# Two-layer model with five gated attention branches and a final RMS norm

A Trainium2 kernel in Tile, and a series of changes to it. Each change is traced through the code, then its result is given.

The kernel runs two layers over 512 tokens of width 1024. Each layer normalises `xs`, projects it with weights split into high and low parts, runs five attention branches, merges them through gates into `lv.acc`, and applies `out_proj` with a residual. The tensor engine accumulates in PSUM banks of three tags (`pj` 3, `S` 2, `T` 3), while the scalar and vector engines evacuate, exponentiate, gate and split. Python generators are interleaved by `weave`, which fixes the order of the code: attention of one branch is placed beside projections of the next. Slots of the tags `raw`, `whi`, `wlo`, `st`, `v`, `Z` and of the PSUM tags are handed out in that order, and the framework derives the semaphores from tile accesses.

## The inputs

The reference program's inputs, by name, type and shape:

~~~text
x: float32 [1, 512, 1024]
mem: float32 [1, 256, 1024]
positions: int32 [1, 512]
norm_g: float32 [2, 1024]
w_in: float32 [2, 1024, 9396]
kv_norm: float32 [2, 128]
w_uk: float32 [2, 128, 256]
w_uv: float32 [2, 128, 256]
fox_bias: float32 [2, 4]
nsa_pe_k: float32 [2, 32, 64]
nsa_pe_v: float32 [2, 32, 64]
nsa_wc1_k: float32 [2, 2048, 128]
nsa_wc2_k: float32 [2, 128, 64]
nsa_wc1_v: float32 [2, 2048, 128]
nsa_wc2_v: float32 [2, 128, 64]
mem_norm: float32 [2, 1024]
w_mem_kv: float32 [2, 1024, 512]
w_branch: float32 [2, 5, 256, 1024]
w_out: float32 [2, 1024, 1024]
final_norm: float32 [1024]
~~~

## The kernel

This version passes the check below. Parts that the changes do not touch are left out, as marked.

~~~python
from contextlib import ExitStack, nullcontext
from types import SimpleNamespace
import numpy as np
import concourse.bass as bass
import concourse.tile as tile
from concourse import mybir
from concourse._compat import with_exitstack
F32 = mybir.dt.float32
F32R = mybir.dt.float32r
BF16 = mybir.dt.bfloat16
I32 = mybir.dt.int32
AF = mybir.ActivationFunctionType
OP = mybir.AluOpType
AX = mybir.AxisListType
PSUM = bass.MemoryType.PSUM
L = 2
D = 1024
T = 512
KT = 8
NB = 4
NM = 256
EPS = 1e-6
NEG = -1e30
REPL = -3e38
NST = 23
IN_LAYOUT = (
    ('dsa_q', 256), ('dsa_ckv', 128), ('idx_q', 128), ('idx_k', 32), ('idx_w', 4), ('dsa_z', 256),
    ('fox_q', 256), ('fox_k', 256), ('fox_v', 256), ('fox_f', 4), ('fox_z', 256),
    ('sb_q', 256), ('sb_k', 256), ('sb_v', 256), ('sb_z', 256),
    ('nsa_q', 256), ('nsa_kc', 64), ('nsa_vc', 64), ('nsa_ks', 64), ('nsa_vs', 64),
    ('nsa_kw', 64), ('nsa_vw', 64), ('nsa_g', 12), ('nsa_z', 256),
    ('mem_q', 256), ('mem_z', 256), ('merge', 5120),
)
OFF = {}
# ... lines 35 to 38 left out
FOXF, IDX_W, GATES = 96, 100, 104
# ... lines 40 to 42 left out
    def c(name, idx):
        return OFF[name] + np.asarray(idx)
# ... lines 45 to 68 left out
PAIRS = [('v2', 'iq'), ('k1', 'k2')]
# ... lines 70 to 74 left out
VTOK = ['sb_v', 'fox_v']
CH = {}
# ... lines 77 to 82 left out
NCH = len(CH)
V_NG, V_MG, V_KV, V_FB, V_PK, V_PV, V_L = 0, 8, 16, 17, 18, 34, 50
V_FIN = 2 * V_L
V_INV, V_OQ, V_OK, V_BD = (V_FIN + i for i in range(8, 12))
V_N = V_BD + 12
# ... lines 88 to 96 left out
        def cols(idx):
            o = np.zeros((KT, 128, 128), f)
            ok = idx >= 0
            o[:, :, ok] = w3[:, :, idx[ok]]
            return o.transpose(1, 0, 2)
# ... lines 102 to 165 left out
def trunk(ctx: ExitStack, tc: tile.TileContext, xt, memt, pos, wall, small, vec, ca, cb, out, dbg=None):
    nc = tc.nc
    dep_info = mybir.DependencyInfo(mybir.DependencyClass.NoSync, mybir.DependencyReason.DATA)
    def after(ins, *earlier):
        for e in earlier:
            if e is not None:
                tc.add_manual_dep(ins.ins, e.ins.name, dep_info, reason="issue order")
    def pool(name, bufs=1, **kw):
        return ctx.enter_context(tc.tile_pool(name=name, bufs=bufs, **kw))
# ... lines 175 to 182 left out
    def slot(name, dt=F32, shape=(128, 512)):
        return st.tile(list(shape), dt, name=name, tag="st")
    def bank(name, tag, shape=(128, 512)):
        return ps.tile(list(shape), F32, name=name, tag=tag, bufs={"pj": 3, "S": 2, "T": 3}[tag])
    xs = big.tile([128, KT, T], F32, name="x0", tag="xa")
    posi = slot("posi", I32)
    VEC = const.tile([128, V_N], F32, name="VEC")
# ... lines 190 to 194 left out
    CA = const.tile([128, 896], F32, name="CA")
    nc.sync.dma_start(CA, ca)
    ident = CA[:, 0:128]
    MB = CA[:, 128:640]
# ... lines 199 to 201 left out
    def vcol(c, n=1):
        return VEC[:, c:c + n]
    ones1 = const.tile([128, 1], F32, name="ones1")
    nc.vector.memset(ones1, 1.0)
    identb = const.tile([128, 128], BF16, name="identb")
    sbm = const.tile([128, 256], BF16, name="sbm")
    ntri = const.tile([128, 128], F32R, name="ntri")
    nones = const.tile([128, 128], F32R, name="nones")
    def cast_constants():
        cbs = st.tile([128, 512], F32, name="cbs", tag="st")
        nc.sync.dma_start(cbs, cb[:, 0:512])
        nc.scalar.activation(identb, ident, AF.Copy)
        nc.scalar.activation(sbm, cbs[:, 0:256], AF.Copy)
        nc.scalar.activation(ntri, cbs[:, 256:384], AF.Copy)
        nc.scalar.activation(nones, cbs[:, 384:512], AF.Copy)
    def mm(out_, lhsT, rhs, start, stop, **kw):
        return nc.tensor.matmul(out_, lhsT, rhs, start=start, stop=stop, **kw)
    def mm3(out_, whi, wlo, rhi, rlo, start, stop):
        mm(out_, whi, rhi, start, False)
        mm(out_, whi, rlo, False, False)
        return mm(out_, wlo, rhi, False, stop)
    def split(raw, hi, lo, scale=None):
        if scale is None:
            nc.scalar.activation(hi, raw, AF.Copy)
            nc.vector.tensor_sub(lo, raw, hi.bitcast(F32))
        else:
            nc.scalar.activation(hi, raw, AF.Copy, scale=scale)
            nc.vector.scalar_tensor_tensor(lo, raw, scale, hi.bitcast(F32), op0=OP.mult, op1=OP.subtract)
    def load(l, key, half):
        with early():
            r = wts.tile([128, 1024], F32, name="wraw", tag="raw", bufs=2)
            nc.sync.dma_start(r, wall[l, CH[key], :, 1024 * half:1024 * half + 1024])
        return r
    def wload(l, key, half):
        r = load(l, key, half)
        with early():
            hi = wts.tile([128, 1024], F32R, name="whi", tag="whi", bufs=3)
            lo = wts.tile([128, 1024], F32R, name="wlo", tag="wlo", bufs=3)
            split(r, hi, lo)
        return hi, lo
    prio = [3000]
    def early():
        return tc.high_priority(offset=prio[0]) if prio[0] else nullcontext()
    def rsqrt4(ss, n, cols):
        v = sm.tile([128, 4], F32, name="rs_v")[:, :cols]
        nc.vector.tensor_scalar(v, ss, 1.0 / n, EPS, op0=OP.mult, op1=OP.add)
        a = sm.tile([128, 4], I32, name="rs_a")[:, :cols]
        nc.vector.tensor_scalar(a, v.bitcast(I32), 1, None, op0=OP.logical_shift_right)
        b = sm.tile([128, 4], I32, name="rs_b")[:, :cols]
        nc.vector.tensor_scalar(b, a, -1.0, 1597463007.0, op0=OP.mult, op1=OP.add)
        y = b.bitcast(F32)
        for _ in range(3):
            t1 = sm.tile([128, 4], F32, name="rs_t")[:, :cols]
            nc.vector.scalar_tensor_tensor(t1, y, -0.5, y, op0=OP.mult, op1=OP.mult)
            t2 = sm.tile([128, 4], F32, name="rs_u")[:, :cols]
            nc.vector.tensor_mul(t2, t1, v)
            y2 = sm.tile([128, 4], F32, name="rs_y")[:, :cols]
            nc.vector.scalar_tensor_tensor(y2, t2, 1.5, y, op0=OP.add, op1=OP.mult)
            y = y2
        return y
    def rowb(cols_ap, n):
        p = bank("rowb", "T")
        for i in range(n):
            nc.tensor.transpose(p[:, 128 * i:128 * i + 128], cols_ap[:, i:i + 1].to_broadcast([128, 128]), ident)
        return p
    def sumsq(tiles, n):
        p = bank("ssq", "T")[:, :4]
        last = None
        for k, sq in enumerate(tiles):
            for i in range(n):
                m = mm(p[:, i:i + 1], sq[:, 128 * i:128 * i + 128], ones1, last is None, k == len(tiles) - 1, skip_group_check=True)
                after(m, last)
                last = m
        return p[:, :n]
# ... lines 276 to 285 left out
    def rows_sb(p, n, name):
        r = slot(name)[:, :n]
        nc.scalar.activation(r, p[:, :n], AF.Copy)
        return r
    def rotary_tables():
        posf = slot("posf")
        nc.vector.tensor_copy(posf, posi)
        TWO_PI = 6.283185307179586
# ... lines 294 to 296 left out
        MAGIC = 12582912.0
# ... lines 298 to 308 left out
        tabs.cosQ = const.tile([128, T], F32, name="cosQ")
        tabs.sinQ = const.tile([128, T], F32, name="sinQ")
        tabs.rot = dr.tile([128, 2, T], F32, name="rot")
# ... lines 312 to 315 left out
    def memory_rows():
        rmem = const.tile([128, NM], F32, name="rmem")
        memp = [slot("memx", shape=(128, 2, NM)) for _ in range(4)]
        for j in range(4):
            nc.sync.dma_start(memp[j], memt[:, 2 * j:2 * j + 2])
        y = rsqrt4(sumsq([squares([memp[k // 2][:, k % 2] for k in range(KT)])], 2), D, 2)
        nc.scalar.activation(rmem, rowb(y, 2)[:, :NM], AF.Copy)
        tabs.rmem = rmem
        yield
    state = {"tanh": [], "ln": [], "set": None, "set2": None, "lnphase": False}
    def lnexp(*a, **k):
        i = nc.scalar.activation(*a, **k)
        after(i, state["set"])
        state["ln"].append(i)
        return i
    def tanh(*a, **k):
        i = nc.scalar.activation(*a, **k)
        after(i, state["set2"])
        state["tanh"].append(i)
        return i
    def ln_phase():
        s1 = nc.scalar.preload_act_table_set("natural_log_exp_and_others")
        after(s1, *state["tanh"])
        state.update(tanh=[], ln=[], set=s1, set2=None, lnphase=True)
    def tanh_phase():
        s2 = nc.scalar.preload_act_table_set("exp_and_others")
        after(s2, *state["ln"])
        state.update(set2=s2, lnphase=False)
    def gate(o, x):
        if state["lnphase"]:
            lnexp(o, x, AF.Exp, scale=-1.0)
            lnexp(o, o, AF.Ln, bias=ones1)
            lnexp(o, o, AF.Exp, scale=-1.0)
            return 2.0, OP.mult
        tanh(o, x, AF.Tanh, scale=0.5)
        return 1.0, OP.add
    def gated(out_, x, y):
        g = wk.tile([128, T], F32, name="G", tag="G", bufs=3)[:x.shape[0], :x.shape[1]]
        c, op = gate(g, x)
        nc.vector.scalar_tensor_tensor(out_, g, c, y, op0=op, op1=OP.mult)
    def rope(p):
        sw = slot("sw")
        for r in range(0, 128, 64):
            a, b = slice(r, r + 32), slice(r + 32, r + 64)
            nc.scalar.activation(sw[a], p[b], AF.Copy)
            nc.scalar.activation(sw[b], p[a], AF.Copy)
        t1 = slot("rt1")
        nc.vector.tensor_mul(t1, p, tabs.cosQ)
        nc.vector.tensor_mul(sw, sw, tabs.sinQ)
        nc.vector.tensor_add(t1, t1, sw)
        return t1
# ... lines 367 to 376 left out
    lower, upper = slice(0, 64), slice(64, 128)
    def low(o, raw, hi, scale):
        if scale is None:
            nc.vector.tensor_sub(o, raw, f32(hi))
        else:
            nc.vector.scalar_tensor_tensor(o, raw, scale, f32(hi), op0=OP.mult, op1=OP.subtract)
    def q_stack(r, scale=0.125):
        res = []
        for a, b in ((lower, upper), (upper, lower)):
            s = slot("Qs", F32R)
            nc.scalar.activation(s[a], r[a], AF.Copy, scale=scale)
            low(s[b], r[a], s[a], scale)
            res.append(s)
        return res
    def k_stack(r, outs, kl):
        for s, a, b in ((outs[0], lower, upper), (outs[1], upper, lower)):
            nc.scalar.activation(s[a], r[a], AF.Copy)
            nc.scalar.activation(s[b], r[a], AF.Copy)
            low(kl[a], r[a], s[a], None)
    def shared_k(r, a):
# ... lines 397 to 403 left out
        return s, kl
    def hl(raw, scale=None, n=T):
        hi = slot("hi", F32R)[:, :n]
        lo = slot("lo", F32R)[:, :n]
        split(raw, hi, lo, scale)
        return hi, lo
    def qk(out_, Q, Ks, Kl, e, qs, ks, stop=True):
        r = slice(64 * e, 64 * e + 64)
        a = mm(out_, Q[:, qs], Ks[:, ks], True, False)
        b = mm(out_, Q[r, qs], Kl[r, ks], False, stop)
        return a, b
    def proj(w, hh, n=T):
        whi, wlo = w
        p = bank("pj", "pj")[:, :n]
        for k in range(KT):
            mm3(p, whi[:, 128 * k:128 * k + 128], wlo[:, 128 * k:128 * k + 128], hh[0][:, k], hh[1][:, k], k == 0, k == KT - 1)
        return p
    def proj_tok(l, key, hh, ntok, o):
        w = [wload(l, key, 0), wload(l, key, 1)]
        for t in range(ntok):
            p = bank("pj", "pj")[:, :256]
            for k in range(KT):
                hi, lo = w[k // 4]
                c = slice(256 * (k % 4), 256 * (k % 4) + 256)
                ts = slice(128 * t, 128 * t + 128)
                mm(p, hh[0][:, k, ts], hi[:, c], k == 0, False)
                mm(p, hh[1][:, k, ts], hi[:, c], False, False)
                mm(p, hh[0][:, k, ts], lo[:, c], False, k == KT - 1)
            evac(o[:, t], p)
            yield
    cnt = [0]
    def evac(o, i):
        cnt[0] += 1
        if cnt[0] % 2:
            nc.scalar.activation(o, i, AF.Copy)
        else:
            nc.vector.tensor_copy(o, i)
    def softmax_p(S, n, mask, sums):
        P = wk.tile([128, T], F32, name="P", tag="P", bufs=3)[:, :n]
        nm = sm.tile([128, 1], F32, name="nm", bufs=6)
        nc.vector.tensor_tensor_reduce(P, S, mask, -1.0, 3e38, OP.add, OP.min, nm)
        nc.scalar.activation(P, P, AF.Exp, bias=nm, scale=-1.0, accum_out=sums)
        return P
    def transposed(P, nblk):
        pt = bank("pt", "T")
        for j in range(nblk):
            nc.tensor.transpose(pt[:, 128 * j:128 * j + 128], P[:, 128 * j:128 * j + 128], ident)
        o = wk.tile([128, T], F32, name="PT", tag="PT", bufs=3)[:, :128 * nblk]
        evac(o, pt[:, :128 * nblk])
        return o
    def pv(Y, pr, e, V, PT, nblk, last):
        for j in range(nblk):
            m = mm(Y[64 * e:64 * e + 64, pr], V(j), PT[:, 128 * j:128 * j + 128], j == 0, j == nblk - 1)
            if j == 0 and last.get(e) is not None:
                after(m, last[e])
        last[e] = m
    def causal_block(i, heads, sums, mask, V, res):
        n = 128 * (i + 1)
        Y, last = None, {}
        for h in range(4):
            S = bank("S", "S")
            heads(h, i, S[:, :max(n, 256)], slice(128 * i, 128 * i + 128), slice(0, max(n, 256)))
            P = softmax_p(S[:, :n], n, mask, sums[:, h:h + 1])
            PT = transposed(P, i + 1)
            if Y is None:
                Y = bank("Y", "T", (128, 2, 128))
# ... lines 470 to 473 left out
    def inv_sums(sums, n):
        r = sm.tile([128, 16], F32, name="rsum", bufs=3)[:, :n]
        nc.vector.tensor_scalar(r, sums, 1e-30, None, op0=OP.max)
        nc.vector.reciprocal(r, r)
        return r
    def head_rows(r, gate=None):
        rb_ = sm.tile([128, 4, 64], F32, name="rb_", bufs=1)
# ... lines 481 to 489 left out
    def finish_y(y, i, Yhl):
        c = slice(128 * i, 128 * i + 128)
        split(y, Yhl[0][:, :, c], Yhl[1][:, :, c])
    def y_tiles():
        a = wk.tile([128, 2, T], F32R, name="yhi", tag="yhi", bufs=2)
        b = wk.tile([128, 2, T], F32R, name="ylo", tag="ylo", bufs=2)
        return a, b
    def yt(name, bufs=2):
        return sm.tile([128, 2, 128], F32, name=name, bufs=bufs)
    def gated_y(i, Y, r, Z, Yhl):
        rows = head_rows(r)
        g = yt("g")
        nc.vector.tensor_mul(g, rows, Z[:, :, 128 * i:128 * i + 128])
        y = yt("y")
        nc.vector.tensor_mul(y, Y, g)
        finish_y(y, i, Yhl)
    xspill = dr.tile([128, KT, T], F32, name="xspill")
    tabs = SimpleNamespace()
    def run(gen):
        for _ in gen:
            pass
    def weave(*gens):
        live = [[0.0, 1.0 / n, k, g] for k, (g, n) in enumerate(gens)]
        while live:
            w = min(live, key=lambda x: (x[0], x[2]))
            w[0] += w[1]
            if next(w[3], "end") == "end":
                live.remove(w)
    def chain(*gens):
        for g in gens:
            yield from g
    def layer(l, xs, ssq):
        vo = l * V_L
        lv = SimpleNamespace()
        def norm():
            lv.wsm = wk.tile([128, 704], F32, name="wsm", tag="wsm", bufs=1)
            nc.sync.dma_start(lv.wsm, small[l])
            rb = rows_sb(rowb(rsqrt4(ssq, D, 4), 4), T, "rb")
            h_hi = big.tile([128, KT, T], F32R, name="h_hi", tag="hhi")
            h_lo = big.tile([128, KT, T], F32R, name="h_lo", tag="hlo")
            for k in range(KT):
                hr = slot("hr")
                nc.vector.scalar_tensor_tensor(hr, xs[:, k], vcol(vo + V_NG + k), rb, op0=OP.mult, op1=OP.mult)
                split(hr, h_hi[:, k], h_lo[:, k])
            lv.hh = (h_hi, h_lo)
        def pj(key, half=0):
            return proj(wload(l, key, half), lv.hh)
        def silu2(key, res):
            Z = wk.tile([128, 2, T], F32, name="Z", tag="Z", bufs=2)
            res.append(Z)
            for p in range(2):
                z = pj((key, 0), p)
                gated(Z[:, p], z, z)
                yield
        def merge(b, Yhl, first=False, last=False):
            for half in range(2):
                wb = wload(l, f'wb{b}', half)
                for m in range(4 * half, 4 * half + 4):
                    gp = pj(('merge', b, 2 * (m // 2)), m % 2)
                    G = wk.tile([128, T], F32, name="G", tag="G", bufs=3)
                    gc, gop = gate(G, gp)
                    p = bank("pj", "pj")
                    for k in range(2):
                        c = slice(512 * k + 128 * (m % 4), 512 * k + 128 * (m % 4) + 128)
                        mm3(p, wb[0][:, c], wb[1][:, c], Yhl[0][:, k], Yhl[1][:, k], k == 0, k == 1)
                    acc = lv.acc[:, m]
                    if first:
                        nc.vector.scalar_tensor_tensor(acc, G, gc, p, op0=gop, op1=OP.mult)
                    else:
                        pr = wk.tile([128, T], F32, name="prod", tag="prod", bufs=2)
                        nc.vector.scalar_tensor_tensor(pr, G, gc, p, op0=gop, op1=OP.mult)
                        nc.vector.tensor_add(acc, acc, pr)
                    if last:
                        g = slot("g_hi", F32R), slot("g_lo", F32R)
                        split(acc, *g)
                        lv.g.append(g)
                    yield
        def small_proj():
# ... lines 568 to 570 left out
            for k, o in enumerate((cosI, sinI)):
                nc.sync.dma_start(o, bass.AP(tensor=rot.tensor, offset=rot[0:1, k].offset, ap=[[0, 4], [64 * T, 2], [4 * T, 16], [1, T]]))
            p = pj('v2')
            lv.v2 = slot("v2")
            nc.scalar.activation(lv.v2, p, AF.Copy)
            yield
            iq = slot("iq")
            nc.scalar.activation(iq, pj('v2', 1), AF.Copy)
            lv.smt = sm.tile([128, NB, 32], F32, name="smt", bufs=1)
            pt = bank("smt_p", "T")
            for i in range(NB):
                nc.tensor.transpose(pt[:, 32 * i:32 * i + 32], lv.v2[fr, 128 * i:128 * i + 128], ident[fr, fr])
            nc.vector.tensor_copy(lv.smt, pt[:, :128].rearrange("p (i c) -> p i c", c=32))
            lv.wI = sm.tile([128, NB, 4], F32, name="wI", bufs=1)
# ... lines 585 to 601 left out
            a = {i: wk.tile([128, 128 * (i + 1)], F32, name=f"score{i}", tag=f"score{i}", bufs=1) for i in range(1, NB)}
            for h in range(4):
# ... lines 604 to 608 left out
                for i in range(1, NB):
                    n = 128 * (i + 1)
                    S = bank("S", "S")[:, :n]
# ... lines 612 to 614 left out
                    else:
                        R = wk.tile([128, T], F32, name="R", tag="P", bufs=3)[:, :n]
                        nc.scalar.activation(R, S, AF.Relu)
                        nc.vector.scalar_tensor_tensor(a[i], R, lv.wI[:, i, h:h + 1], a[i], op0=OP.mult, op1=OP.add)
                yield
            for i in range(1, NB):
                nc.vector.tensor_add(a[i][:, 128 * i:], a[i][:, 128 * i:], tri)
            lv.work = a
            lv.sel_mask = [tri]
        fr = slice(96, 128)
        def forget_gates():
            u = slot("fu")
            nc.vector.tensor_scalar(u[fr], lv.v2[fr], VEC[fr, vo + V_FB:vo + V_FB + 1], None, op0=OP.add)
            fe = slot("fe")
            nc.scalar.activation(fe[fr], u[fr], AF.Abs)
            lnexp(fe[fr], fe[fr], AF.Exp, scale=-1.0)
            lnexp(fe[fr], fe[fr], AF.Ln, bias=ones1[fr])
            nc.vector.scalar_tensor_tensor(u[fr], u[fr], 0.0, fe[fr], op0=OP.min, op1=OP.subtract)
            nc.vector.memset(fe[fr], 1.0)
            nc.vector.tensor_tensor_scan(lv.v2[fr], fe[fr], u[fr], 0.0, OP.mult, OP.add)
        def forget_rows():
            chi = slot("chi", F32R)
            clo = slot("clo", F32R)
            split(lv.v2[fr], chi[fr], clo[fr])
            cbt = slot("cbt")
            nc.sync.dma_start(cbt[fr], cb[fr, 512:1024])
            sel = slot("sel", F32R)
            nc.scalar.activation(sel[fr], cbt[fr], AF.Copy)
            lv.FE = []
            for k, oc in ((0, V_OQ), (2, V_OK)):
                p = bank("fox_e", "pj")
                mm(p, sel[fr, 128 * k:128 * k + 128], chi[fr], True, False)
                mm(p, sel[fr, 128 * k + 128:128 * k + 256], clo[fr], False, True)
                e_ = slot("FE", F32R)
                nc.vector.tensor_scalar(e_, p, vcol(oc), None, op0=OP.add)
                lv.FE.append(e_)
        def topk():
            for r in range(16):
                for i in range(1, NB):
                    m8 = sm.tile([128, 8], F32, name="m8", bufs=4)
                    nc.vector.max(m8, lv.work[i])
                    nc.vector.match_replace(lv.work[i], m8, lv.work[i], REPL)
                    yield
            for i in range(1, NB):
                nc.vector.tensor_scalar(lv.work[i], lv.work[i], -2e38, NEG, op0=OP.is_ge, op1=OP.mult)
                lv.sel_mask.append(lv.work[i])
                yield
        def qk_pair(qkey, pr, Q, K, Kl):
            Q += q_stack(pj((qkey, pr)))
            yield
            p = pj((qkey, pr), 1)
            kk = [slot("Ks", F32R) for _ in range(3)]
            k_stack(p, kk, kk[2])
            K += kk[:2]
            Kl.append(kk[2])
            yield
        def sb_pair(pr):
            yield from qk_pair('sb_q', pr, lv.QC, lv.KC, lv.KlC)
        def sb_v():
            lv.VC = wk.tile([128, NB, 256], F32, name="VC", tag="v", bufs=1)
            yield from proj_tok(l, 'sb_v', lv.hh, NB, lv.VC)
        def sb_attn(pr):
            SPW = [512, 384, 256, 256]
            if pr == 0:
                sp = big.tile([128, 6, T], F32R, name="sp", tag="xa")
                lv.SP = [[sp[:, 2 * min(j, 2) + s, 256 * (j == 3):256 * (j == 3) + SPW[j]] for s in range(2)] for j in range(4)]
                for s in range(2):
                    nc.vector.memset(f32(lv.SP[3][s][:, 0:128]), 0.0)
            SP = lv.SP
            Y = None
            for e in range(2):
                h = 2 * pr + e
                r = slice(64 * e, 64 * e + 64)
                for j in (3, 2, 1, 0):
                    n = SPW[j]
                    q0 = T - n
                    w = T - 128 * j
                    z = bank("sbz", "S" if j % 2 else "T")[:, :n]
                    ks = slice(128 * j, 128 * j + 128)
                    mm(z, lv.KC[h][:, ks], lv.QC[h][:, q0:], True, False)
                    mm(z, lv.KlC[pr][r, ks], lv.QC[h][r, q0:], False, False)
                    mw = n - w + 128
                    mm(z[:, :mw], identb, sbm[:, 256 - mw:], False, True)
                    zw = z[:, n - w:]
                    t = wk.tile([128, T], F32, name="sp_t", tag="P", bufs=3)[:, :w]
                    nc.scalar.activation(t, zw, AF.Abs)
                    lnexp(t, t, AF.Exp, scale=-1.0)
                    lnexp(t, t, AF.Ln, bias=ones1)
                    nc.vector.scalar_tensor_tensor(t, zw, 0.0, t, op0=OP.max, op1=OP.add)
                    shi, slo = (x[:, n - w:] for x in SP[j])
                    nc.vector.tensor_copy(shi, t)
                    nc.vector.tensor_sub(slo, t, f32(shi))
                    for jj in range(3, j - 1, -1):
                        nn = SPW[jj]
                        lhs = ntri if jj == j else nones
                        for s in range(2):
                            mm(z[:, n - nn:], lhs, SP[jj][s], False, jj == j and s == 1,
                               skip_group_check=True)
                    a = wk.tile([128, T], F32, name="sb_a", tag="PT", bufs=3)[:, :w]
                    lnexp(a, zw, AF.Exp)
                    if Y is None:
                        Y = bank("Yc", "T")
                    mm(Y[64 * e:64 * e + 64, 128 * j:], lv.VC[:, j, 64 * h:64 * h + 64], a, j == 3, j == 0, skip_group_check=True)
                    yield
            if pr == 0:
                lv.YC = y_tiles()
            y = slot("yC")
            nc.vector.tensor_mul(y, Y, lv.ZC[0][:, pr])
            split(y, lv.YC[0][:, pr], lv.YC[1][:, pr])
        def dsa_proj():
            p = pj('ckv')
            ck = slot("ck")
            nc.scalar.activation(ck, p, AF.Copy)
            csq = slot("csq")
            nc.scalar.activation(csq, ck, AF.Square)
            yield
            y = rsqrt4(sumsq([csq], 4), 128, 4)
            lv.QA, lv.KA, lv.KlA = [], [], []
            for pr in range(2):
                lv.QA += q_stack(rope(pj(('dsa_q', 0), pr)))
                yield
            rows = rowb(y, 4)
            nc.vector.scalar_tensor_tensor(ck, ck, vcol(vo + V_KV), rows, op0=OP.mult, op1=OP.mult)
            ch, cl = hl(ck)
            yield
            uhi = wts.tile([128, 512], F32R, name="uhi", tag="whi", bufs=3)
            ulo = wts.tile([128, 512], F32R, name="ulo", tag="wlo", bufs=3)
            split(lv.wsm[:, 0:512], uhi, ulo)
            for pr in range(2):
                p = bank("pj", "pj")
                c = slice(128 * pr, 128 * pr + 128)
                mm3(p, uhi[:, c], ulo[:, c], ch, cl, True, True)
                kk = [slot("Ks", F32R) for _ in range(3)]
                k_stack(rope(p), kk, kk[2])
                lv.KA += kk[:2]
                lv.KlA.append(kk[2])
            lv.VA = wk.tile([128, NB, 256], F32, name="VA", tag="v", bufs=1)
            for t in range(NB):
                p = bank("pj", "pj")[:, :256]
                ts = slice(128 * t, 128 * t + 128)
                mm(p, ch[:, ts], uhi[:, 256:], True, False)
                mm(p, cl[:, ts], uhi[:, 256:], False, False)
                mm(p, ch[:, ts], ulo[:, 256:], False, True)
                evac(lv.VA[:, t], p)
            yield
        def dsa_attn():
            lv.YA = y_tiles()
            for i in range(NB):
                sums = sm.tile([128, 4], F32, name="sumsA", bufs=3)
                res = []
                yield from causal_block(i, lambda h, i_, o, qs, ks: qk(o, lv.QA[h], lv.KA[h], lv.KlA[h // 2], h % 2, qs, ks), sums,
                                        lv.sel_mask[i], lambda h, j: lv.VA[:, j, 64 * h:64 * h + 64], res)
                gated_y(i, res[0], inv_sums(sums, 4), lv.ZA[0], lv.YA)
            if dbg is not None:
                dump(nc, dbg, l, 0, lv.YA)
        def nsa_proj():
            kr = rope(pj('k1'))
            yield
            XK = slot("XK")
            XV = slot("XV")
            for X, src in ((XK, kr), (XV, lv.v2)):
                nc.scalar.activation(X[0:64], src[0:64], AF.Copy)
                nc.scalar.activation(X[64:128, 0:T - 1], src[0:64, 1:T], AF.Copy)
            lv.KS = shared_k(kr, upper)
            xbs = []
            for X, pc in ((XK, V_PK), (XV, V_PV)):
                xb = slot("xb", shape=(128, 16, 32))
                nc.vector.memset(xb[:, :, 31:32], 0.0)
                src = bass.AP(tensor=X.tensor, offset=X.offset, ap=[X.ap[0], [2, 16], [16, 31]])
                nc.vector.tensor_add(xb[:, :, 0:31], src, vcol(vo + pc, 16)[:, :, None].to_broadcast([128, 16, 31]))
                xbs.append(xb)
            lv.KW = shared_k(rope(pj('k1', 1)), lower)
            yield
            p = pj('ckv', 1)
            vraw = slot("vraw")
            nc.scalar.activation(vraw, p, AF.Copy)
            hid = bank("hid", "pj")[0:64, :128]
            for c, key in enumerate(('wc1k', 'wc1v')):
                for half in range(2):
                    r = load(l, key, half)
                    for m in range(8):
                        mm(hid[32 * c:32 * c + 32], xbs[c][:, 8 * half + m], r[:, 128 * m:128 * m + 128],
                           half == 0 and m == 0, half == 1 and m == 7)
            ht = sm.tile([64, 128], F32, name="ht", bufs=1)
            gated(ht, hid, hid)
            yield
            pt = bank("vt", "T")
            for j in range(NB):
                nc.tensor.transpose(pt[:, 128 * j:128 * j + 128], vraw[:, 128 * j:128 * j + 128], ident)
            lv.VSW = slot("VSW")
            nc.vector.tensor_copy(lv.VSW, pt)
            qr = [rope(pj(('nsa_q', 0)))]
            lv.QD = q_stack(qr[0])
            yield
            hp = bank("hidT", "T")[:, :64]
            nc.tensor.transpose(hp, ht, ident[0:64, 0:64])
            hT = sm.tile([128, 32 * 5], F32, name="hT", bufs=1)
            nc.scalar.activation(hT[:, 0:32], hp[:, 0:32], AF.Copy, scale=0.5)
            nc.vector.tensor_scalar(hT[:, 32:160].rearrange("p (r n) -> p r n", n=32), hp[:, None, 32:64].to_broadcast([128, 4, 32]),
                                    0.5, None, op0=OP.mult)
            qr.append(rope(pj(('nsa_q', 0), 1)))
            lv.QD += q_stack(qr[1])
            yield
            kcb = []
            kp = bank("kcp", "T")[:, :32]
            mm(kp, lv.wsm[:, 512:640], hT[:, 0:32], True, True)
            for pr in range(2):
                kb = sm.tile([128, 4, 32], F32, name=f"kcb{pr}", bufs=1)
# ... lines 823 to 827 left out
            vcb = sm.tile([128, 4, 64], F32, name="vcb", bufs=1)
# ... lines 829 to 832 left out
            ST = slot("ST")
# ... lines 834 to 840 left out
            mx = sm.tile([128, 16], F32, name="mx", bufs=1)
# ... lines 842 to 846 left out
            csum = sm.tile([128, 16], F32, name="csum", bufs=1)
            nc.vector.tensor_reduce(csum, lcf, AX.X, OP.add)
            rc = inv_sums(csum, 16)
            lv.gt = sm.tile([128, NB, 12], F32, name="gt", bufs=1)
            gc, gop = gate(lv.gt, lv.smt[:, :, GATES - 96:GATES - 84])
            nc.vector.tensor_scalar(lv.gt, lv.gt, gc, 0.5, op0=gop, op1=OP.mult)
            rg = sm.tile([128, NB, 4], F32, name="rg", bufs=1)
# ... lines 854 to 859 left out
            PC = slot("PC")
# ... lines 861 to 863 left out
        def nsa_attn():
            lv.YD = y_tiles()
            for i in range(NB):
                parts = []
                for b, (Kk, vo_) in enumerate(((lv.KS, 0), (lv.KW, 64))):
                    sums = sm.tile([128, 4], F32, name="sumsD", bufs=4)
                    res = []
                    yield from causal_block(i, lambda h, i_, o, qs, ks: qk(o, lv.QD[h], Kk[0], Kk[1], h % 2, qs, ks), sums,
                                            MB[:, 384 - 128 * i:], lambda h, j: lv.VSW[:, 128 * j + vo_:128 * j + vo_ + 64], res)
                    rows = head_rows(inv_sums(sums, 4), lv.gt[:, i, 4 + 4 * b:8 + 4 * b])
                    rs_ = yt("rs_", 1)
                    nc.scalar.activation(rs_, rows, AF.Copy)
                    o_ = yt("od")
                    nc.vector.tensor_mul(o_, res[0], rs_)
                    parts.append(o_)
                c = slice(128 * i, 128 * i + 128)
                oc = bank("oc", "T", (128, 2, 128))
                for pr in range(2):
                    mm(oc[:, pr], lv.vcb[:, 128 * pr:128 * pr + 128], lv.PC[:, c], True, True)
                nc.vector.tensor_add(parts[0], parts[0], parts[1])
                nc.vector.tensor_add(parts[0], parts[0], oc)
                y = yt("y")
                nc.vector.tensor_mul(y, parts[0], lv.ZD[0][:, :, c])
                finish_y(y, i, lv.YD)
            if dbg is not None:
                dump(nc, dbg, l, 3, lv.YD)
        def fox_proj():
            lv.QB, lv.KB, lv.KlB = [], [], []
            for pr in range(2):
                yield from qk_pair('fox_q', pr, lv.QB, lv.KB, lv.KlB)
            lv.VB = wk.tile([128, NB, 256], F32, name="VB", tag="v", bufs=1)
            yield from proj_tok(l, 'fox_v', lv.hh, NB, lv.VB)
            forget_rows()
        def fox_s(h, i, o, qs, ks):
            qk(o, lv.QB[h], lv.KB[h], lv.KlB[h // 2], h % 2, qs, ks, stop=False)
            mm(o, lv.FE[0][32 * h:32 * h + 4, qs], lv.FE[1][32 * h:32 * h + 4, ks], False, True)
        def fox_attn():
            lv.YB = y_tiles()
            for i in range(NB):
                sums = sm.tile([128, 4], F32, name="sumsB", bufs=3)
                res = []
                yield from causal_block(i, fox_s, sums, MB[:, 384 - 128 * i:], lambda h, j: lv.VB[:, j, 64 * h:64 * h + 64], res)
                gated_y(i, res[0], inv_sums(sums, 4), lv.ZB[0], lv.YB)
            if dbg is not None:
                dump(nc, dbg, l, 1, lv.YB)
        def mem_proj():
            m = [y_tiles() for _ in range(2)]
            mh = [[m[k // 4][c].rearrange("p a (b n) -> p (a b) n", n=NM)[:, k % 4] for k in range(KT)] for c in range(2)]
            for j in range(2):
                mx_ = wts.tile([128, 4, NM], F32, name="mraw", tag="raw", bufs=2)
                nc.sync.dma_start(mx_, memt[:, 4 * j:4 * j + 4])
                for i in range(4):
                    k = 4 * j + i
                    nc.vector.scalar_tensor_tensor(mx_[:, i], mx_[:, i], vcol(vo + V_MG + k), tabs.rmem, op0=OP.mult, op1=OP.mult)
                    split(mx_[:, i], mh[0][k], mh[1][k])
            class Rows:
                def __init__(self, t):
                    self.t = t
                def __getitem__(self, key):
                    return self.t[key[1]] if len(key) == 2 else self.t[key[1]][:, key[2]]
            mh = [Rows(t) for t in mh]
            lv.KE = []
            KlE = slot("KlE", F32R, (128, 2, NM))
            lv.KlE = [KlE[:, 0], KlE[:, 1]]
            for pr in range(2):
                p = proj(wload(l, 'memk', pr), mh, NM)
                ke = slot("KE", F32R, (128, 2, NM))
                k_stack(p, (ke[:, 0], ke[:, 1]), KlE[:, pr])
                lv.KE += [ke[:, 0], ke[:, 1]]
                yield
            lv.VE = slot("VE", shape=(128, 2, 256))
            yield from proj_tok(l, 'memv', mh, 2, lv.VE)
        def memq_proj():
            lv.QE = []
            for pr in range(2):
                lv.QE += q_stack(pj(('mem_q', 0), pr))
                yield
        def mem_attn():
            lv.YE = y_tiles()
            for i in range(NB):
                sums = sm.tile([128, 4], F32, name="sumsE", bufs=3)
                Y = None
                qs = slice(128 * i, 128 * i + 128)
                last = {}
                for pr in range(2):
                    P = wk.tile([128, T], F32, name="P", tag="P", bufs=3)
                    for e in range(2):
                        h = 2 * pr + e
                        S = bank("S", "S")[:, :NM]
                        qk(S, lv.QE[h], lv.KE[h], lv.KlE[pr], e, qs, slice(0, NM))
                        nm = sm.tile([128, 1], F32, name="nm", bufs=6)
                        nc.vector.tensor_reduce(nm, S, AX.X, OP.max, negate=True)
                        nc.scalar.activation(P[:, NM * e:NM * e + NM], S, AF.Exp, bias=nm, accum_out=sums[:, h:h + 1])
                    PT = transposed(P, 4)
                    if Y is None:
                        Y = bank("Y", "T", (128, 2, 128))
                    for e in range(2):
                        h = 2 * pr + e
                        pv(Y, pr, e, lambda j: lv.VE[:, j, 64 * h:64 * h + 64], PT[:, NM * e:NM * e + NM], 2, last)
                    if pr == 0:
                        yield
                gated_y(i, Y, inv_sums(sums, 4), lv.ZE[0], lv.YE)
                yield
            if dbg is not None:
                dump(nc, dbg, l, 4, lv.YE)
        def out_proj():
            class Rows:
                def __init__(self, part):
                    self.part = part
                def __getitem__(self, key):
                    return lv.g[key[1]][self.part]
            gg = (Rows(0), Rows(1))
            xn = big.tile([128, KT, T], F32, name="xn", tag="xa")
            def tiles():
                for m in range(KT):
                    xo = slot("xo")
                    nc.sync.dma_start(xo, (xt if l == 0 else xspill)[:, m])
                    p = proj(wload(l, f'wo{m // 2}', m % 2), gg)
                    nc.vector.scalar_tensor_tensor(xn[:, m], p, 0.25, xo, op0=OP.mult, op1=OP.add)
                    if l + 1 < L:
                        nc.sync.dma_start(xspill[:, m], xn[:, m])
                    yield xn[:, m]
            return xn, sumsq([squares(tiles())], 4)
        lv.ZA, lv.ZB, lv.ZC, lv.ZD, lv.ZE, lv.g = [], [], [], [], [], []
        lv.QC, lv.KC, lv.KlC = [], [], []
        prio[0] = 3000 if l else 0
        if l:
            run(mem_proj())
        norm()
        prio[0] = 3000 if l else 0
        if l == 0:
            weave((chain(sb_pair(0), sb_v()), 6), (chain(tabg, memory_rows()), 4))
            cast_constants()
            prio[0] = 3000
        else:
            run(chain(sb_pair(0), sb_v()))
        ln_phase()
        ixp = small_proj()
        weave((sb_attn(0), 8), (chain(silu2('sb_z', lv.ZC), mem_proj() if l == 0 else (), take(ixp, 2), sb_pair(1)), 12 if l == 0 else 6))
        tk = topk()
        nsa = nsa_proj()
        weave((sb_attn(1), 8), (chain(memq_proj(), ixp, silu2('mem_z', lv.ZE), take(nsa, 2)), 12))
        tanh_phase()
        lv.acc = big.tile([128, KT, T], F32, name="acc", tag="xa")
        weave((mem_attn(), 8), (chain(merge(2, lv.YC, first=True), nsa, silu2('nsa_z', lv.ZD)), 17), (take(tk, 18), 18))
        weave((nsa_attn(), 32), (chain(merge(4, lv.YE), dsa_proj(), silu2('dsa_z', lv.ZA)), 15), (tk, 36))
        weave((dsa_attn(), 16), (chain(merge(3, lv.YD), fox_proj(), silu2('fox_z', lv.ZB)), 18))
        weave((fox_attn(), 16), (merge(0, lv.YA), 8))
        run(merge(1, lv.YB, last=True))
        return out_proj()
    def take(gen, n):
        for _ in range(n):
            yield next(gen)
    def lazy(f):
        yield from f()
    tabg = rotary_tables()
    run(take(tabg, 2))
    ssq = sumsq([squares([xs[:, k] for k in range(KT)])], 4)
    for l in range(L):
        xs, ssq = layer(l, xs, ssq)
    rb = rows_sb(rowb(rsqrt4(ssq, D, 4), 4), T, "rb")
    for k in range(KT):
        o = slot("o")
        nc.vector.scalar_tensor_tensor(o, xs[:, k], vcol(V_FIN + k), rb, op0=OP.mult, op1=OP.mult)
        nc.sync.dma_start(out[:, k], o)
def dump(nc, dbg, l, n, Yhl):
    nc.sync.dma_start(dbg[l, n, 0], Yhl[0].bitcast(F32))
    nc.sync.dma_start(dbg[l, n, 1], Yhl[1].bitcast(F32))
_INS = ['xt', 'memt', 'pos', 'wall', 'small', 'vec', 'ca', 'cb']
def kernel(**inputs):
# ... lines 1034 to 1038 left out
    for name in _INS:
        a = laid[name]
        arrays[f"in_{name}_dram"] = a
        args.append(nc.dram_tensor(f"in_{name}_dram", a.shape, mybir.dt.from_np(a.dtype), kind="ExternalInput").ap())
    o = nc.dram_tensor("out_0_dram", (128, KT, T), F32, kind="ExternalOutput").ap()
# ... lines 1044 to 1049 left out
~~~

## The check

Each version is built for the chip and then run in the instruction-level simulator with its race detector on. The run must end, and the outputs must be finite and agree with the reference within bounds. A version can fail by a data race (a PSUM bank conflict among them), a semaphore race, a deadlock, NaN or inf, wrong values, a read of memory that it has not written, or a refusal by the build. The simulator fills memory that was never written with NaN and refuses most reads of bytes that still belong to an earlier tile. Tile gives a tile its slot at its first write; tiles of one tag take their slots in the order in which the code first writes them, while other ready work may be reordered; a deadlock over slots is found when the kernel is built.

## Change 1, to the kernel above

~~~diff
--- before.py
+++ after.py
@@ -730,13 +730,15 @@
             yield
             y = rsqrt4(sumsq([csq], 4), 128, 4)
             lv.QA, lv.KA, lv.KlA = [], [], []
-            for pr in range(2):
-                lv.QA += q_stack(rope(pj(('dsa_q', 0), pr)))
-                yield
+            lv.QA += q_stack(rope(pj(('dsa_q', 0))))
             rows = rowb(y, 4)
             nc.vector.scalar_tensor_tensor(ck, ck, vcol(vo + V_KV), rows, op0=OP.mult, op1=OP.mult)
             ch, cl = hl(ck)
             yield
+            lv.QA += q_stack(rope(pj(('dsa_q', 0), 1)))
+            yield
+            za = silu2('dsa_z', lv.ZA)
+            yield next(za)
             uhi = wts.tile([128, 512], F32R, name="uhi", tag="whi", bufs=3)
             ulo = wts.tile([128, 512], F32R, name="ulo", tag="wlo", bufs=3)
             split(lv.wsm[:, 0:512], uhi, ulo)
@@ -757,6 +759,7 @@
                 mm(p, ch[:, ts], ulo[:, 256:], False, True)
                 evac(lv.VA[:, t], p)
             yield
+            yield next(za)
         def dsa_attn():
             lv.YA = y_tiles()
             for i in range(NB):
@@ -1005,9 +1008,9 @@
         weave((sb_attn(1), 8), (chain(memq_proj(), ixp, silu2('mem_z', lv.ZE), take(nsa, 2)), 12))
         tanh_phase()
         lv.acc = big.tile([128, KT, T], F32, name="acc", tag="xa")
-        weave((mem_attn(), 8), (chain(merge(2, lv.YC, first=True), nsa, silu2('nsa_z', lv.ZD)), 17), (take(tk, 18), 18))
-        weave((nsa_attn(), 32), (chain(merge(4, lv.YE), dsa_proj(), silu2('dsa_z', lv.ZA)), 15), (tk, 36))
-        weave((dsa_attn(), 16), (chain(merge(3, lv.YD), fox_proj(), silu2('fox_z', lv.ZB)), 18))
+        weave((mem_attn(), 8), (merge(2, lv.YC, first=True), 8), (chain(nsa, silu2('nsa_z', lv.ZD)), 9), (take(tk, 18), 18))
+        weave((nsa_attn(), 32), (merge(4, lv.YE), 8), (dsa_proj(), 7), (tk, 36))
+        weave((dsa_attn(), 16), (merge(3, lv.YD), 8), (chain(fox_proj(), silu2('fox_z', lv.ZB)), 10))
         weave((fox_attn(), 16), (merge(0, lv.YA), 8))
         run(merge(1, lv.YB, last=True))
         return out_proj()
~~~

The change moves the `dsa_z` projection into `dsa_proj`, and weaves each `merge` as a generator of its own beside the projections that used to follow it. Two things are to be checked: whether both halves of `lv.ZA[0]` are written before `dsa_attn` reads them, and whether `merge` and `proj_tok`, holding weights across yields, can always get their `whi`, `wlo` and `pj` slots in code order.

`silu2('dsa_z', lv.ZA)` fills `Z[:, 0]` before its first yield and `Z[:, 1]` before its second. `dsa_proj` calls `next(za)` twice, and the second weave runs every generator to its end before the third starts `dsa_attn`. Both halves of `lv.ZA[0]` are written ahead of `gated_y`.

In the third weave the steps are 1/16, 1/8 and 1/10. The projections' fifth step, at 0.4, is `proj_tok`'s block 0: it takes two `whi` slots, both read until block 3. At 0.5 `merge(3, lv.YD)` goes before block 1 and enters `half` 1. Its `wb` takes the third of three `whi` slots, and the gate's `pj(('merge', b, 2 * (m // 2)), m % 2)` needs a fourth.

`wb` is released by `mm3` calls coded after `gp`, through `m` = 7; `proj_tok`'s pairs are released by blocks 1 to 3. Those blocks and the `mm3` calls write `pj` tiles that follow `gp` in code order. `gp` cannot be written without its `whi`. The circle is closed.

Verdict: it deadlocks.

Result: the version deadlocked.

~~~text
DeadlockException: Deadlock detected!
Tile wraw_4676 (needed by I-4677, InstDMACopy from kernel.py::233) is waiting for a slot of tag 'raw' of pool 'wts' (bufs=2); all of that tag's slots are held by wraw_4430, wraw_4557.
Tile whi_4432 (needed by I-4434, InstActivation from kernel.py::225) is waiting for a slot of tag 'whi' (without tag= or offset=, a tile's tag is its name) of pool 'wts' (bufs=3); all of that tag's slots are held by whi_4342, whi_4348, whi_4426.
Tile S_4996 (needed by I-4997, InstMatmult from kernel.py::218) is waiting for a slot of tag 'S' (without tag= or offset=, a tile's tag is its name) of pool 'ps' (bufs=2); all of that tag's slots are held by S_4920, S_4983.
If the tiles on a line above must be live at the same time, raise bufs= for their tag or give some of them another tag.
[cut]
~~~

## Change 2, to the kernel above

~~~diff
--- before.py
+++ after.py
@@ -730,13 +730,15 @@
             yield
             y = rsqrt4(sumsq([csq], 4), 128, 4)
             lv.QA, lv.KA, lv.KlA = [], [], []
-            for pr in range(2):
-                lv.QA += q_stack(rope(pj(('dsa_q', 0), pr)))
-                yield
+            lv.QA += q_stack(rope(pj(('dsa_q', 0))))
             rows = rowb(y, 4)
             nc.vector.scalar_tensor_tensor(ck, ck, vcol(vo + V_KV), rows, op0=OP.mult, op1=OP.mult)
             ch, cl = hl(ck)
             yield
+            lv.QA += q_stack(rope(pj(('dsa_q', 0), 1)))
+            yield
+            za = silu2('dsa_z', lv.ZA)
+            yield next(za)
             uhi = wts.tile([128, 512], F32R, name="uhi", tag="whi", bufs=3)
             ulo = wts.tile([128, 512], F32R, name="ulo", tag="wlo", bufs=3)
             split(lv.wsm[:, 0:512], uhi, ulo)
@@ -757,6 +759,7 @@
                 mm(p, ch[:, ts], ulo[:, 256:], False, True)
                 evac(lv.VA[:, t], p)
             yield
+            yield next(za)
         def dsa_attn():
             lv.YA = y_tiles()
             for i in range(NB):
@@ -892,7 +895,8 @@
             for pr in range(2):
                 yield from qk_pair('fox_q', pr, lv.QB, lv.KB, lv.KlB)
             lv.VB = wk.tile([128, NB, 256], F32, name="VB", tag="v", bufs=1)
-            yield from proj_tok(l, 'fox_v', lv.hh, NB, lv.VB)
+            run(proj_tok(l, 'fox_v', lv.hh, NB, lv.VB))
+            yield
             forget_rows()
         def fox_s(h, i, o, qs, ks):
             qk(o, lv.QB[h], lv.KB[h], lv.KlB[h // 2], h % 2, qs, ks, stop=False)
@@ -1005,9 +1009,9 @@
         weave((sb_attn(1), 8), (chain(memq_proj(), ixp, silu2('mem_z', lv.ZE), take(nsa, 2)), 12))
         tanh_phase()
         lv.acc = big.tile([128, KT, T], F32, name="acc", tag="xa")
-        weave((mem_attn(), 8), (chain(merge(2, lv.YC, first=True), nsa, silu2('nsa_z', lv.ZD)), 17), (take(tk, 18), 18))
-        weave((nsa_attn(), 32), (chain(merge(4, lv.YE), dsa_proj(), silu2('dsa_z', lv.ZA)), 15), (tk, 36))
-        weave((dsa_attn(), 16), (chain(merge(3, lv.YD), fox_proj(), silu2('fox_z', lv.ZB)), 18))
+        weave((mem_attn(), 8), (merge(2, lv.YC, first=True), 8), (chain(nsa, silu2('nsa_z', lv.ZD)), 9), (take(tk, 18), 18))
+        weave((nsa_attn(), 32), (merge(4, lv.YE), 8), (dsa_proj(), 7), (tk, 36))
+        weave((dsa_attn(), 16), (merge(3, lv.YD), 8), (chain(fox_proj(), silu2('fox_z', lv.ZB)), 7))
         weave((fox_attn(), 16), (merge(0, lv.YA), 8))
         run(merge(1, lv.YB, last=True))
         return out_proj()
~~~

The change weaves `merge` separately from the projections, steps `dsa_z` inside `dsa_proj`, and runs `fox_v`'s `proj_tok` to its end in one step. Two things are to be checked: whether the `whi` and `wlo` tiles held across yields leave slots for every later weight load, and whether `VB`, written in that one step, can wait for `dsa_attn`'s reads of `VA` in the single `v` slot.

In the third weave the steps are 1/16, 1/8 and 1/7. `merge(3, lv.YD)` holds one `wb` pair over four steps. The projections' fifth step, at 4/7, falls between `m` = 4 and `m` = 5 and loads two pairs, which makes three of three `whi` and `wlo`. `run(proj_tok(...))` codes all four token blocks in that step, so every read of both pairs precedes the next `wload`. In the second weave `uhi` and `ulo` are written and last read inside one step, beside one `wb`. Each later load waits only for reads coded before it.

`VB` is first written by block 0's `evac`, so it takes the `v` slot after `dsa_attn`'s last read of `VA`. Until then three blocks fill the three `pj` banks, and block 3 and the next gate wait. `dsa_attn` computes on `bank("S", "S")`, `bank("pt", "T")` and `bank("Y", "T")` from finished `QA`, `KA`, `VA` and both halves of `ZA`. It reaches its end without those banks, `VA` is released, and the blocks drain.

Verdict: it passes the check.

Result: the version passed the check.

## Change 3, on top of change 2

~~~diff
--- before.py
+++ after.py
@@ -791,16 +791,24 @@
             p = pj('ckv', 1)
             vraw = slot("vraw")
             nc.scalar.activation(vraw, p, AF.Copy)
-            hid = bank("hid", "pj")[0:64, :128]
+            yield
+            hs = sm.tile([64, 128], F32, name="ht", bufs=1)
             for c, key in enumerate(('wc1k', 'wc1v')):
+                rows = slice(32 * c, 32 * c + 32)
                 for half in range(2):
-                    r = load(l, key, half)
-                    for m in range(8):
-                        mm(hid[32 * c:32 * c + 32], xbs[c][:, 8 * half + m], r[:, 128 * m:128 * m + 128],
-                           half == 0 and m == 0, half == 1 and m == 7)
-            ht = sm.tile([64, 128], F32, name="ht", bufs=1)
-            gated(ht, hid, hid)
-            yield
+                    hid = bank("hid", "pj")[rows, :128]
+                    for q in range(2):
+                        r = slot("wc1")
+                        nc.sync.dma_start(r, wall[l, CH[key], :, 1024 * half + 512 * q:1024 * half + 512 * q + 512])
+                        for m in range(4):
+                            mm(hid, xbs[c][:, 8 * half + 4 * q + m], r[:, 128 * m:128 * m + 128], q == 0 and m == 0, q == 1 and m == 3)
+                    if half == 0:
+                        nc.scalar.activation(hs[rows], hid, AF.Copy)
+                    else:
+                        nc.vector.tensor_add(hs[rows], hs[rows], hid)
+                    yield
+            ht = hs
+            gated(ht, ht, ht)
             pt = bank("vt", "T")
             for j in range(NB):
                 nc.tensor.transpose(pt[:, 128 * j:128 * j + 128], vraw[:, 128 * j:128 * j + 128], ident)
~~~

The change loads the `wc1k` and `wc1v` weights in 512-column pieces into `st` slots, and sums two `hid` partial results in SBUF, with a yield after each. Two things are to be checked: whether the two partial sums in `hs` cover all sixteen blocks exactly once for each row group, and whether `st` always has a slot for the next `wc1` beside the tiles held across the new yields.

For each `c`, the index `8 * half + 4 * q + m` runs through 0 to 15 once, and the weight columns start at 128 times that index. Each `hid` bank takes eight matmuls, with start at `q == 0 and m == 0` and stop at `q == 1 and m == 3`. Half 0 is copied to `hs[rows]` and half 1 is added, with only `hid` in PSUM; the Trainium skill's page "PSUM — Partial Sum Buffer" allows one such input. Rows 0:32 and 32:64 are both complete before `gated(ht, ht, ht)`, which reads `ht` into `G` and then multiplies in place.

Across the new yields `st` holds four `QE`, two `KE`, `KlE`, `VE`, `lv.v2`, two `xb`, `vraw` and the pairs `s, kl` of `KS` and `KW`: sixteen of `NST = 23`. Each step loads two `wc1` tiles, and each is last read by four matmuls of that step. `hid` is evacuated to `hs` before the yield. Seven free slots serve two requests, and no `wc1` release depends on later code.

Verdict: it passes the check.

Result: the version passed the check.

## Change 4, on top of change 2

~~~diff
--- before.py
+++ after.py
@@ -895,8 +895,7 @@
             for pr in range(2):
                 yield from qk_pair('fox_q', pr, lv.QB, lv.KB, lv.KlB)
             lv.VB = wk.tile([128, NB, 256], F32, name="VB", tag="v", bufs=1)
-            run(proj_tok(l, 'fox_v', lv.hh, NB, lv.VB))
-            yield
+            yield from proj_tok(l, 'fox_v', lv.hh, NB, lv.VB)
             forget_rows()
         def fox_s(h, i, o, qs, ks):
             qk(o, lv.QB[h], lv.KB[h], lv.KlB[h // 2], h % 2, qs, ks, stop=False)
~~~

The change lets `fox_proj` yield after each token block of `proj_tok` again, where it ran all four blocks in one step. Two things are to be checked: whether `merge(3, lv.YD)` can get its `whi`, `wlo` and `pj` slots between blocks while `proj_tok` holds two weight pairs, and whether `VB` takes the single `v` slot only after `dsa_attn`'s last read of `VA`.

The third weave advances by 1/16, 1/8 and 1/7. `merge(3, lv.YD)` reaches `m` = 4 at 0.5, where `wb` for `half` 1 takes a `whi` slot that is read until `m` = 7. The projections' fifth step, at 4/7, is block 0 of `proj_tok`; its two pairs take the other two slots and are read until block 3. At 5/8, before block 1 at 5/7, `merge` runs `m` = 5 and its `gp` needs a fourth `whi` out of three.

Block 1's `p` is a `pj` tile coded after `gp`, and so are the `p` banks of the `mm3` calls that have still to read `wb`, from `m` = 5 on. Tiles of one tag are first written in code order, so all of them wait for `gp`'s first matmul. That matmul waits for a `whi` slot, and the three holders release theirs only through those later `pj` tiles.

`VB` is first written by block 0's `evac`, after `VA` leaves the single `v` slot. That order holds, but it returns only block 0's bank and no weight slot. The circle stays closed.

Verdict: it deadlocks.

Result: the version deadlocked.

~~~text
DeadlockException: Deadlock detected!
Tile whi_4507 (needed by I-4509, InstActivation from kernel.py::225) is waiting for a slot of tag 'whi' (without tag= or offset=, a tile's tag is its name) of pool 'wts' (bufs=3); all of that tag's slots are held by whi_4387, whi_4453, whi_4459.
Tile wraw_4729 (needed by I-4730, InstDMACopy from kernel.py::233) is waiting for a slot of tag 'raw' of pool 'wts' (bufs=2); all of that tag's slots are held by wraw_4505, wraw_4624.
Tile S_4996 (needed by I-4997, InstMatmult from kernel.py::218) is waiting for a slot of tag 'S' (without tag= or offset=, a tile's tag is its name) of pool 'ps' (bufs=2); all of that tag's slots are held by S_4920, S_4983.
If the tiles on a line above must be live at the same time, raise bufs= for their tag or give some of them another tag.
[cut]
~~~

## Change 5, on top of change 3

~~~diff
--- before.py
+++ after.py
@@ -730,15 +730,13 @@
             yield
             y = rsqrt4(sumsq([csq], 4), 128, 4)
             lv.QA, lv.KA, lv.KlA = [], [], []
-            lv.QA += q_stack(rope(pj(('dsa_q', 0))))
+            for pr in range(2):
+                lv.QA += q_stack(rope(pj(('dsa_q', 0), pr)))
+                yield
             rows = rowb(y, 4)
             nc.vector.scalar_tensor_tensor(ck, ck, vcol(vo + V_KV), rows, op0=OP.mult, op1=OP.mult)
             ch, cl = hl(ck)
             yield
-            lv.QA += q_stack(rope(pj(('dsa_q', 0), 1)))
-            yield
-            za = silu2('dsa_z', lv.ZA)
-            yield next(za)
             uhi = wts.tile([128, 512], F32R, name="uhi", tag="whi", bufs=3)
             ulo = wts.tile([128, 512], F32R, name="ulo", tag="wlo", bufs=3)
             split(lv.wsm[:, 0:512], uhi, ulo)
@@ -759,7 +757,6 @@
                 mm(p, ch[:, ts], ulo[:, 256:], False, True)
                 evac(lv.VA[:, t], p)
             yield
-            yield next(za)
         def dsa_attn():
             lv.YA = y_tiles()
             for i in range(NB):
@@ -903,8 +900,7 @@
             for pr in range(2):
                 yield from qk_pair('fox_q', pr, lv.QB, lv.KB, lv.KlB)
             lv.VB = wk.tile([128, NB, 256], F32, name="VB", tag="v", bufs=1)
-            run(proj_tok(l, 'fox_v', lv.hh, NB, lv.VB))
-            yield
+            yield from proj_tok(l, 'fox_v', lv.hh, NB, lv.VB)
             forget_rows()
         def fox_s(h, i, o, qs, ks):
             qk(o, lv.QB[h], lv.KB[h], lv.KlB[h // 2], h % 2, qs, ks, stop=False)
@@ -1017,9 +1013,9 @@
         weave((sb_attn(1), 8), (chain(memq_proj(), ixp, silu2('mem_z', lv.ZE), take(nsa, 2)), 12))
         tanh_phase()
         lv.acc = big.tile([128, KT, T], F32, name="acc", tag="xa")
-        weave((mem_attn(), 8), (merge(2, lv.YC, first=True), 8), (chain(nsa, silu2('nsa_z', lv.ZD)), 9), (take(tk, 18), 18))
-        weave((nsa_attn(), 32), (merge(4, lv.YE), 8), (dsa_proj(), 7), (tk, 36))
-        weave((dsa_attn(), 16), (merge(3, lv.YD), 8), (chain(fox_proj(), silu2('fox_z', lv.ZB)), 7))
+        weave((mem_attn(), 8), (chain(merge(2, lv.YC, first=True), nsa, silu2('nsa_z', lv.ZD)), 17), (take(tk, 18), 18))
+        weave((nsa_attn(), 32), (chain(merge(4, lv.YE), dsa_proj(), silu2('dsa_z', lv.ZA)), 15), (tk, 36))
+        weave((dsa_attn(), 16), (chain(merge(3, lv.YD), fox_proj(), silu2('fox_z', lv.ZB)), 18))
         weave((fox_attn(), 16), (merge(0, lv.YA), 8))
         run(merge(1, lv.YB, last=True))
         return out_proj()
~~~

The change chains each `merge` with its projections again and moves `dsa_z` back out of `dsa_proj`, while keeping the `wc1` loads in `st` slots. Two things are to be checked: whether `st` has slots for `wc1` at the point where `nsa` now runs beside `mem_attn`, and whether the weights that `proj_tok` holds across yields leave `whi` and `wlo` slots for whatever is woven with it.

After `tanh_phase()` the weave beside `mem_attn` holds `chain(merge(2, lv.YC, first=True), nsa, ...)`, so the `wc1` steps follow all eight merge steps. `merge` takes `st` slots only under `if last:`. Live in `st` there are four `QE`, two `KE`, `KlE`, `VE`, `lv.v2`, two `xb`, `vraw` and the pairs `s, kl` of `KS` and `KW`, sixteen of `NST = 23`. Each step loads two `wc1` tiles and last reads them in its own matmuls, so slots are there.

In the third weave the chain finishes `merge(3, lv.YD)`, its last `wb` reads included, before `fox_proj` starts. Between `proj_tok`'s blocks stand only `dsa_attn` steps, whose scores, transposes and `Y` use tags `S` and `T`. Two of three `whi` and `wlo` are held, and the next load, `fox_z`, is coded after block 3. `memv`'s blocks in layer 0 stand beside `sb_attn(0)`, which reads no weights. `uhi` and `ulo` live inside one step. `silu2('dsa_z', lv.ZA)` ends in the second weave, before `dsa_attn` reads it.

Verdict: it passes the check.

Result: the version passed the check.

## Change 6, on top of change 2

~~~diff
--- before.py
+++ after.py
@@ -979,11 +979,13 @@
             gg = (Rows(0), Rows(1))
             xn = big.tile([128, KT, T], F32, name="xn", tag="xa")
             def tiles():
+                xo = []
                 for m in range(KT):
-                    xo = slot("xo")
-                    nc.sync.dma_start(xo, (xt if l == 0 else xspill)[:, m])
+                    while len(xo) < min(m + 3, KT):
+                        xo.append(slot("xo"))
+                        nc.sync.dma_start(xo[-1], (xt if l == 0 else xspill)[:, len(xo) - 1])
                     p = proj(wload(l, f'wo{m // 2}', m % 2), gg)
-                    nc.vector.scalar_tensor_tensor(xn[:, m], p, 0.25, xo, op0=OP.mult, op1=OP.add)
+                    nc.vector.scalar_tensor_tensor(xn[:, m], p, 0.25, xo[m], op0=OP.mult, op1=OP.add)
                     if l + 1 < L:
                         nc.sync.dma_start(xspill[:, m], xn[:, m])
                     yield xn[:, m]
~~~

The change makes `out_proj` issue the residual loads into `xo` up to two columns ahead of the projection that uses them. Two things are to be checked: whether every `xo[m]` holds column `m` of `xt` or `xspill` when it is added, and whether `st` has room for three live `xo` tiles beside the sixteen tiles of `lv.g` and the other slots in use.

The loop appends until `xo` has `min(m + 3, KT)` entries, and after an append `len(xo) - 1` is the new entry's index. Entry i is therefore loaded from column i: 0, 1 and 2 at `m` = 0, one more at each `m` up to 5, none at 6 and 7. The add names `xo[m]`. In layer 0 the source is the input `xt`. In layer 1 it is `xspill`, whose eight columns layer 0 stored from `xn`; `if l + 1 < L` is false in layer 1, so no store follows that could change a column loaded early.

`merge(1, lv.YB, last=True)` appends two `st` tiles per `m`, sixteen in all. Its first `mm3` reads `lv.YB` over all 512 columns, so the attention tiles of `fox_attn` have been read by then. At any point of the code at most `xo[m]`, `xo[m + 1]` and `xo[m + 2]` are still to be read: nineteen with `lv.g`, of `NST = 23`, which leaves four for whatever `squares`, left out here, takes. `xo[m + 3]` is coded after the add of `xo[m]` and at worst waits for it; that add needs its projection's `g`, weights and `pj` bank and no later `st` slot.

Verdict: it passes the check.

Result: the version passed the check.

## Change 7, on top of change 3

~~~diff
--- before.py
+++ after.py
@@ -22,7 +22,7 @@
 EPS = 1e-6
 NEG = -1e30
 REPL = -3e38
-NST = 23
+NST = 25
 IN_LAYOUT = (
     ('dsa_q', 256), ('dsa_ckv', 128), ('idx_q', 128), ('idx_k', 32), ('idx_w', 4), ('dsa_z', 256),
     ('fox_q', 256), ('fox_k', 256), ('fox_v', 256), ('fox_f', 4), ('fox_z', 256),
@@ -420,17 +420,22 @@
         return p
     def proj_tok(l, key, hh, ntok, o):
         w = [wload(l, key, 0), wload(l, key, 1)]
-        for t in range(ntok):
-            p = bank("pj", "pj")[:, :256]
-            for k in range(KT):
-                hi, lo = w[k // 4]
-                c = slice(256 * (k % 4), 256 * (k % 4) + 256)
-                ts = slice(128 * t, 128 * t + 128)
-                mm(p, hh[0][:, k, ts], hi[:, c], k == 0, False)
-                mm(p, hh[1][:, k, ts], hi[:, c], False, False)
-                mm(p, hh[0][:, k, ts], lo[:, c], False, k == KT - 1)
-            evac(o[:, t], p)
-            yield
+        for t in range(0, ntok, 2):
+            p = bank("pj", "pj", (128, 2, 256))
+            last = None
+            for u in range(2):
+                for k in range(KT):
+                    hi, lo = w[k // 4]
+                    c = slice(256 * (k % 4), 256 * (k % 4) + 256)
+                    ts = slice(128 * (t + u), 128 * (t + u) + 128)
+                    for a, b in ((hh[0], hi), (hh[1], hi), (hh[0], lo)):
+                        last = acc_mm(p[:, u], a[:, k, ts], b[:, c], last)
+            evac(o[:, t:t + 2], p)
+            yield
+    def acc_mm(p, a, b, last):
+        m = mm(p, a, b, last is None, False, skip_group_check=True)
+        after(m, last)
+        return m
     cnt = [0]
     def evac(o, i):
         cnt[0] += 1
@@ -525,6 +530,7 @@
             lv.wsm = wk.tile([128, 704], F32, name="wsm", tag="wsm", bufs=1)
             nc.sync.dma_start(lv.wsm, small[l])
             rb = rows_sb(rowb(rsqrt4(ssq, D, 4), 4), T, "rb")
+            yield
             h_hi = big.tile([128, KT, T], F32R, name="h_hi", tag="hhi")
             h_lo = big.tile([128, KT, T], F32R, name="h_lo", tag="hlo")
             for k in range(KT):
@@ -556,9 +562,8 @@
                     if first:
                         nc.vector.scalar_tensor_tensor(acc, G, gc, p, op0=gop, op1=OP.mult)
                     else:
-                        pr = wk.tile([128, T], F32, name="prod", tag="prod", bufs=2)
-                        nc.vector.scalar_tensor_tensor(pr, G, gc, p, op0=gop, op1=OP.mult)
-                        nc.vector.tensor_add(acc, acc, pr)
+                        nc.vector.scalar_tensor_tensor(G, G, gc, p, op0=gop, op1=OP.mult)
+                        nc.vector.tensor_add(acc, acc, G)
                     if last:
                         g = slot("g_hi", F32R), slot("g_lo", F32R)
                         split(acc, *g)
@@ -633,12 +638,12 @@
             nc.vector.memset(fe[fr], 1.0)
             nc.vector.tensor_tensor_scan(lv.v2[fr], fe[fr], u[fr], 0.0, OP.mult, OP.add)
         def forget_rows():
-            chi = slot("chi", F32R)
-            clo = slot("clo", F32R)
+            chi = wts.tile([128, T], F32R, name="chi", tag="whi", bufs=3)
+            clo = wts.tile([128, T], F32R, name="clo", tag="wlo", bufs=3)
             split(lv.v2[fr], chi[fr], clo[fr])
-            cbt = slot("cbt")
+            cbt = wts.tile([128, 512], F32, name="cbt", tag="raw", bufs=2)
             nc.sync.dma_start(cbt[fr], cb[fr, 512:1024])
-            sel = slot("sel", F32R)
+            sel = wts.tile([128, 512], F32R, name="sel", tag="wlo", bufs=3)
             nc.scalar.activation(sel[fr], cbt[fr], AF.Copy)
             lv.FE = []
             for k, oc in ((0, V_OQ), (2, V_OK)):
@@ -759,7 +764,6 @@
                 mm(p, ch[:, ts], ulo[:, 256:], False, True)
                 evac(lv.VA[:, t], p)
             yield
-            yield next(za)
         def dsa_attn():
             lv.YA = y_tiles()
             for i in range(NB):
@@ -987,11 +991,13 @@
             gg = (Rows(0), Rows(1))
             xn = big.tile([128, KT, T], F32, name="xn", tag="xa")
             def tiles():
+                xo = []
                 for m in range(KT):
-                    xo = slot("xo")
-                    nc.sync.dma_start(xo, (xt if l == 0 else xspill)[:, m])
+                    while len(xo) < min(m + 3, KT):
+                        xo.append(slot("xo"))
+                        nc.sync.dma_start(xo[-1], (xt if l == 0 else xspill)[:, len(xo) - 1])
                     p = proj(wload(l, f'wo{m // 2}', m % 2), gg)
-                    nc.vector.scalar_tensor_tensor(xn[:, m], p, 0.25, xo, op0=OP.mult, op1=OP.add)
+                    nc.vector.scalar_tensor_tensor(xn[:, m], p, 0.25, xo[m], op0=OP.mult, op1=OP.add)
                     if l + 1 < L:
                         nc.sync.dma_start(xspill[:, m], xn[:, m])
                     yield xn[:, m]
@@ -999,12 +1005,14 @@
         lv.ZA, lv.ZB, lv.ZC, lv.ZD, lv.ZE, lv.g = [], [], [], [], [], []
         lv.QC, lv.KC, lv.KlC = [], [], []
         prio[0] = 3000 if l else 0
+        nm = norm()
+        next(nm)
         if l:
             run(mem_proj())
-        norm()
+        run(nm)
         prio[0] = 3000 if l else 0
         if l == 0:
-            weave((chain(sb_pair(0), sb_v()), 6), (chain(tabg, memory_rows()), 4))
+            weave((chain(sb_pair(0), sb_v()), 4), (chain(tabg, memory_rows()), 4))
             cast_constants()
             prio[0] = 3000
         else:
@@ -1017,8 +1025,8 @@
         weave((sb_attn(1), 8), (chain(memq_proj(), ixp, silu2('mem_z', lv.ZE), take(nsa, 2)), 12))
         tanh_phase()
         lv.acc = big.tile([128, KT, T], F32, name="acc", tag="xa")
-        weave((mem_attn(), 8), (merge(2, lv.YC, first=True), 8), (chain(nsa, silu2('nsa_z', lv.ZD)), 9), (take(tk, 18), 18))
-        weave((nsa_attn(), 32), (merge(4, lv.YE), 8), (dsa_proj(), 7), (tk, 36))
+        weave((mem_attn(), 8), (merge(2, lv.YC, first=True), 8), (chain(nsa, silu2('nsa_z', lv.ZD)), 13), (take(tk, 18), 18))
+        weave((nsa_attn(), 32), (merge(4, lv.YE), 8), (dsa_proj(), 9), (tk, 36))
         weave((dsa_attn(), 16), (merge(3, lv.YD), 8), (chain(fox_proj(), silu2('fox_z', lv.ZB)), 7))
         weave((fox_attn(), 16), (merge(0, lv.YA), 8))
         run(merge(1, lv.YB, last=True))
~~~

The change raises `NST`, pairs token blocks in one `pj` bank, splits `norm`, moves `forget_rows` tiles to `wts`, prefetches `xo`, and drops the second `next(za)`. Two things are to be checked: whether `p[:, 1]` in `proj_tok` sums correctly when only the bank's first matmul has `start`, and whether both halves of `lv.ZA[0]` are written before `dsa_attn` reads them.

`p` holds 2 x 256 fp32 values per partition, 2048 bytes, one bank. `acc_mm` sets `start` only while `last` is None, and `after(m, last)` keeps all 48 matmuls in order. By the Trainium skill's page "PSUM — Partial Sum Buffer", that first matmul clears the written bits of the whole bank on the quadrants it writes, here all four. The 25th matmul, the first on `p[:, 1]`, finds clear bits and overwrites; the next 23 add. `proj_tok` sums correctly.

`silu2` appends `Z` and writes `Z[:, 0]` before its first yield, and writes `Z[:, 1]` only when it is advanced again. `za` is local to `dsa_proj`, where one `yield next(za)` is left, before `uhi`. The second weave runs `dsa_proj()` and no other `dsa_z` step, so `Z[:, 1]` is never written.

`dsa_attn` at `i` = 0 calls `gated_y`, whose `Z[:, :, 128 * i:128 * i + 128]` reads both halves. Tag `Z` has two slots and this is the layer's fourth `Z`, so the unwritten half still holds an earlier gate's bytes. On the chip heads 2 and 3 would be multiplied by that stale gate.

Verdict: it reads memory that it has not written, or goes out of bounds.

Result: the version read memory that it had not written, or went out of bounds.

~~~text
RuntimeError: Attempt to read data for sbuf tensor Z_3036 (id: 517) accessed memory that's potentially conflicting with
  - Z_1317 (line 544, id: 215)
~~~
